# A change to a kernel

A Trainium2 kernel in Tile. Each change is traced through the code before it is run; then its result is given, and at the end why.

## The inputs

From the reference program:

~~~python
D_MODEL = 1024
BATCH = 1
SEQ = 256
DEPTH = 2
HEAD_DIM = 64
POOL_WIDTH = D_MODEL // 4
POOL_WINDOWS = (2, 4, 8, 16)
N_POOL_GROUPS = len(POOL_WINDOWS)
POOL_GROUP_DIM = POOL_WIDTH // N_POOL_GROUPS
CONV_WIDTH = (3 * D_MODEL) // 8
CONV_KERNEL = 31
SGU_WIDTH = D_MODEL - POOL_WIDTH - CONV_WIDTH
SGU_HEADS = SGU_WIDTH // HEAD_DIM
CHUNK = 128
D_MIX = POOL_WIDTH + CONV_WIDTH + SGU_WIDTH
D_IN = POOL_WIDTH + 2 * CONV_WIDTH + 2 * SGU_WIDTH
D_FF = ((8 * D_MODEL // 3 + 127) // 128) * 128
N_EXPERTS = 8
TOP_K = 2
D_FF_EXPERT = 7 * D_MODEL // 2
N_MOD = 6
EPS = 1e-6
CTX_LEN = 256
GRID_W = 64
HG_WIDTH = D_MODEL // 2
HG_DIM = 128
HG_HEADS = HG_WIDTH // HG_DIM
CHUNK_2 = 64
DA_WIDTH = D_MODEL // 4
DA_HEADS = 4
DA_V = DA_WIDTH // DA_HEADS
DA_QK = DA_V // 2
DA_QK_WIDTH = DA_HEADS * 2 * DA_QK
Q_BLOCK = 128
ROPE_THETA = 10000.0
ROPE_AXIS_DIM = DA_QK // 2
FT_WIDTH = D_MODEL // 4
FT_GROUPS = 4
MIX_WIDTH = HG_WIDTH + DA_WIDTH + FT_WIDTH
def setup_inputs(seed=0):
    out = dict(first_inputs(seed))
    for name, value in second_inputs(seed + 1).items():
        if name != "x":
            out[name + "_2"] = value
    return out
def setup_inputs(seed=0):
    import zlib
    import numpy as np
    out = dict(_drawn_inputs(seed))
    spreads = {}
    factors = {'conv_b': 5.903,
     'conv_ln_b': 4.011,
     'router_b': 4.011,
     'norm_g_2': 3.037,
     'hg_lb_logits_2': 8.0,
     'hg_onorm_2': 8.0,
     'da_subln_2': 8.0}
    for name, (base, spread) in spreads.items():
        noise = np.random.default_rng([zlib.crc32(name.encode()), seed]).standard_normal(out[name].shape)
        drawn = base * np.exp(spread * noise) if base else spread * noise
        out[name] = __import__('jax').numpy.asarray(drawn.astype(out[name].dtype))
    for name, factor in factors.items():
        out[name] = (out[name] * factor).astype(out[name].dtype)
    return out
~~~

## The kernel

This version passes the check below. Parts that the changes do not touch are left out, as marked.

~~~python
import math
from contextlib import ExitStack
import numpy as np
import concourse.bass as bass
import concourse.tile as tile
from concourse import mybir
F32 = mybir.dt.float32
F32R = mybir.dt.float32r
I32 = mybir.dt.int32
U8 = mybir.dt.uint8
AF = mybir.ActivationFunctionType
ALU = mybir.AluOpType
# ... lines 13 to 63 left out
class Task:
    def __init__(self, b, gen, res, key):
        self.b, self.gen, self.res, self.key, self.at = b, gen, res, key, None
    def step(self, n=1):
        for _ in range(n):
# ... lines 69 to 74 left out
class Builder:
    def __init__(self, tc, A, out, es, taps=None):
# ... lines 77 to 84 left out
        w = [pool(f"w{i}", n) for i, n in enumerate(W_BUFS)]
        h = [pool(f"h{i}", n) for i, n in enumerate(H_BUFS)]
        sp = [pool(f"s{i}", n) for i, n in enumerate(S_BUFS)]
        k = [pool(f"k{i}", n) for i, n in enumerate(K_BUFS)]
        g = [pool(f"g{i}", n) for i, n in enumerate(G_BUFS)]
        m = [pool(f"m{i}", n) for i, n in enumerate(M_BUFS)]
        a = [pool(f"a{i}", n, space=bass.MemoryType.PSUM) for i, n in enumerate(A_BUFS)]
        pt = [pool(f"t{i}", n, space=bass.MemoryType.PSUM) for i, n in enumerate(T_BUFS)]
        a0, a1, t0, t1, t2 = [a[0]], [a[1]], [pt[0]], [pt[1]], [pt[2]]
        s0, s1, s2, s3 = sp
        wl, hl = [w[0], w[1]] * 3 + [w[0], w[2]], [h[0], h[1]] * 2 + [h[0], h[2], h[0]]
        w1, h1, hm = [w[1]] * 3 + [w[2]], [h[1]] * 2 + [h[2]], [h[0], h[0], w[2]] + [h[0], h[0], h[2]]
# ... lines 97 to 126 left out
    def s2(self, *shape, dt=F32, pool=None):
        return self.shaped(self.tile(pool or self.R.s, 512, dt), shape)
# ... lines 129 to 138 left out
    def m1(self, w, dt=F32):
        return self.tile(self.R.m, 16, dt)[:, :w]
# ... lines 141 to 157 left out
    def tapx(self, name, xs):
        for t in range(2):
            for n in range(2):
                self.tap(f"{name}_{t}_{n}", xs[t][n])
# ... lines 162 to 170 left out
    def wparts(self, dram):
        kt, n = dram.shape[1], dram.shape[2]
        st = max(1, 1024 // n)
        for k0 in range(0, kt, st):
            ks = min(st, kt - k0)
            src = self.wload(dram[:, k0:k0 + ks])
            h, l = (self.shaped(self.htile(), (ks, n)) for _ in range(2))
            self.split(h, l, src)
            yield k0, ks, h, l
    def mm3(self, ps, lh, ll, rh, rl, first, last, start=None):
        mm = self.nc.tensor.matmul
        before = self.mark
        skip = start is not None
        i = mm(ps, lh, rh, start=start if skip else first, stop=False, skip_group_check=skip)
        if first:
# ... lines 186 to 209 left out
    def burst(self, products):
        first, *rest = products
        i = self.nc.tensor.matmul(*first[0], **first[1])
# ... lines 213 to 218 left out
    def half_rsqrt(self, h, w):
        V = self.nc.vector
        j = self.m1(w, I32)
        V.tensor_scalar(j, h.bitcast(I32), -0.5, float(0x5F3759DF - 0x400000 - 2 ** 31), op0=ALU.mult, op1=ALU.add)
        y = j.bitcast(F32)
        for _ in range(3):
            t, z = self.m1(w), self.m1(w)
# ... lines 226 to 230 left out
    def rsqrt(self, x, w, n):
        h = self.m1(w)
# ... lines 233 to 237 left out
    def rstd(self, ss):
        V, m = self.nc.vector, self.m1(8)
        h, y = m[:, 0:1], m[:, 1:2]
        V.scalar_tensor_tensor(h, ss[:, 0:1], 0.5 * EPS, ss[:, 1:2], op0=ALU.add, op1=ALU.add)
        V.tensor_scalar(y.bitcast(I32), h.bitcast(I32), -0.5, float(0x5F3759DF - 0x400000 - 2 ** 31),
# ... lines 243 to 249 left out
    def rstd_rows(self, xs):
        r = []
        for t in range(2):
            ss = self.m1(2)
# ... lines 254 to 260 left out
    def xnorm(self, xs, r, pool=None):
# ... lines 262 to 288 left out
    def norm_affine(self, xs, Aff, Bff):
        return [self.affine_split(ps, kp, Aff, Bff) for kp, ps in enumerate(self.scaled_t(xs, self.rstd_rows(xs)))]
# ... lines 291 to 377 left out
    def proj(self, *a):
        for _ in self.proj_parts(*a):
            pass
    def proj_parts(self, H, w, n, evac, kind="a"):
        ps = [self.acc(n, kind=kind) for _ in range(2)]
# ... lines 383 to 398 left out
    def ffn(self, H, gu, dn, nu, part, size=2, fine=False):
# ... lines 400 to 402 left out
        def unit(u):
            ps = [self.acc(2, 256, kind="aw") for _ in range(2)]
# ... lines 405 to 421 left out
        def down(si, n):
            sec = secs[si]
            ka, kb = 2 * sec[0], 2 * sec[-1] + 2
            ps = [self.acc(512, kind="aw") for _ in range(2)]
# ... lines 426 to 441 left out
        for kind, i in todo:
            yield from unit(i) if kind == "u" else down(*i)
            yield
    def wout(self, M, w, korder, done, both=False):
        for k in korder:
            if not isinstance(M[k], tuple):
# ... lines 448 to 451 left out
                for q, j in enumerate(ks):
# ... lines 453 to 466 left out
    def add_gated(self, xs, t, n, ps, G):
        V = self.nc.vector
        y = self.st(512)
        V.tensor_mul(y, ps, G)
        V.tensor_add(xs[t][n], y, xs[t][n])
    def mixer1(self, l, H, M):
# ... lines 473 to 484 left out
        for i in range(4):
            ps = [self.acc(256) for _ in range(2)]
# ... lines 487 to 516 left out
        def v_evac(t, ps):
            st, mv = self.m1(6), self.m1(2)
# ... lines 519 to 560 left out
        pt = [self.tp(384) for _ in range(2)]
        yn = []
        for t in range(2):
            for i in range(3):
                nc.tensor.transpose(pt[t][:, i * 128:i * 128 + 128], ys[i][:, t * 128:t * 128 + 128], idn)
            st, mv = self.m1(6), self.m1(2)
# ... lines 567 to 633 left out
    def block1_mix(self, xs, m, l):
# ... lines 635 to 638 left out
        yield from self.mixer1(l, H, M)
    def block1_out(self, xs, m, l):
        M = self.M1
        def done(n, ps):
            G = self.gate_bc(m, 2, 0, n)
            for t in range(2):
                self.add_gated(xs, t, n, ps[t], G)
        yield from self.wout(M, self.A["wout"][l], KO, done)
    def block1_ffn(self, xs, m):
# ... lines 648 to 650 left out
        G = [self.gate_bc(m, 5, 0, n) for n in range(2)]
        def part(si, nsec, t, n, ps):
            self.add_gated(xs, t, n, ps, G[n])
        yield from self.ffn(H, self.A["fgu"], self.A["fdn"], 11, part)
    def moe(self, xs, m):
# ... lines 656 to 658 left out
        keep = [self.affine_f32(ps, kp, Aff, Bff, self.xpools[0])
                for kp, ps in enumerate(self.scaled_t(xs, self.rstd_rows(xs)))]
        rw = self.pp("rw").rearrange("p (k e) -> p k e", k=8)
        rb = self.m1(8)
        nc.gpsimd.dma_start(rb, A["router_b"][0:1].to_broadcast([P, 8]))
        lg = self.m1(16).rearrange("p (t e) -> p t e", t=2)
# ... lines 665 to 669 left out
        self.hrow = [self.dram(T) for _ in range(2)]
# ... lines 671 to 682 left out
        def m28():
            return self.m1(16).rearrange("p (t e) -> p t e", t=2)
# ... lines 685 to 687 left out
        def top(v):
            mx = self.m1(2)
            V.tensor_reduce(mx, v, AX.X, ALU.max)
            c = m28()
            V.tensor_tensor(c, v, bc8(mx), op=ALU.is_ge)
            V.tensor_tensor(c, c, rev, op=ALU.mult)
            r = self.m1(2)
            V.tensor_reduce(r, c, AX.X, ALU.max)
            oh = m28()
            V.tensor_tensor(oh, rev, bc8(r), op=ALU.is_equal)
            return mx, oh
        m1_, oh1 = top(lg)
        l2 = m28()
        V.scalar_tensor_tensor(l2, oh1, -3.0e38, lg, op0=ALU.mult, op1=ALU.add)
        m2_, oh2 = top(l2)
        d = self.m1(2)
        V.tensor_sub(d, m2_, m1_)
        e2 = self.m1(2)
        S.activation(e2, d, AF.Exp)
        w1, w2 = self.m1(2), self.m1(2)
        V.tensor_scalar(w1, e2, 1.0, None, op0=ALU.add)
        V.reciprocal(w1, w1)
        V.tensor_mul(w2, e2, w1)
        cp = self.cp
        cw = cp.tile([P, 2, 8], F32, name="cw")
        sel = cp.tile([P, 2, 8], F32, name="sel")
        pos = cp.tile([P, 2, 8], F32, name="pos")
        t1 = m28()
        V.tensor_tensor(t1, oh1, bc8(w1), op=ALU.mult)
        V.tensor_tensor(cw, oh2, bc8(w2), op=ALU.mult)
        V.tensor_add(cw, cw, t1)
        V.tensor_add(sel, oh1, oh2)
        tri = self.cc("tri")
        pc = self.ms(8)
        for t in range(2):
            nc.tensor.matmul(pc, ones, sel[:, t], start=t == 0, stop=t == 1)
        n8 = self.m1(8)
        V.scalar_tensor_tensor(n8, pc, 8.0, self.cc("rev8"), op0=ALU.mult, op1=ALU.subtract)
        cnt8 = self.m1(8)
        V.tensor_copy(cnt8, pc)
        for t in range(2):
            ps = self.ms(8)
            if t:
                nc.tensor.matmul(ps, ones, sel[:, 0], start=True, stop=False)
            nc.tensor.matmul(ps, tri, sel[:, t], start=t == 0, stop=True)
            V.scalar_tensor_tensor(pos[:, t], ps, 1.0, sel[:, t], op0=ALU.add, op1=ALU.mult)
        V.tensor_scalar(pos, pos, 1.0, None, op0=ALU.subtract)
        b8 = [P, 8, 8]
        less = self.g1(64).rearrange("p (a b) -> p a b", a=8)
        V.tensor_tensor(less, n8[:, None, :].to_broadcast(b8), n8[:, :, None].to_broadcast(b8), op=ALU.is_lt)
        rank = self.m1(8)
        V.tensor_reduce(rank, less, AX.X, ALU.add)
        i8 = self.cc("iota")[:, 0:8]
        perm = self.g1(64).rearrange("p (a b) -> p a b", a=8)
        V.tensor_tensor(perm, rank[:, None, :].to_broadcast(b8), i8[:, :, None].to_broadcast(b8), op=ALU.is_equal)
        def ranked(out, v):
            j = self.g1(64).rearrange("p (a b) -> p a b", a=8)
            V.tensor_tensor(j, perm, v[:, None, :].to_broadcast(b8), op=ALU.mult)
            V.tensor_reduce(out, j, AX.X, ALU.add)
        eid = cp.tile([P, 8], I32, name="eid")
        f8 = self.m1(8)
        ranked(f8, i8)
        V.tensor_copy(eid, f8)
        caps = self.m1(8)
        V.memset(caps[:, 0:4], 64.0)
        V.memset(caps[:, 4:8], 128.0)
        c8 = self.m1(8)
        ranked(c8, cnt8)
        V.tensor_sub(c8, c8, caps)
        mx = self.m1(1)
        V.tensor_reduce(mx, c8, AX.X, ALU.max)
        V.tensor_scalar(mx, mx, 128.0, None, op0=ALU.add)
        cnt = cp.tile([P, 1], I32, name="cnt")
        V.tensor_copy(cnt, mx)
        pos_r = cp.tile([P, 2, 8], F32, name="pos_r")
        cwt = cp.tile([P, 2, 8, 2], F32, name="cwt")
        for t in range(2):
            ranked(pos_r[:, t], pos[:, t])
            ranked(cwt[:, t, :, 0], cw[:, t])
            V.tensor_copy(cwt[:, t, :, 1], self.cc("tok1")[:, t:t + 1].to_broadcast([P, 8]))
        self.tap("cw", cw)
        self.tap("pos", pos)
        G = [self.gate_bc(m, 5, 0, n) for n in range(2)]
        G2 = self.s2(512)
        for n in range(2):
# ... lines 773 to 778 stand in the diff
        nmax = nc.values_load(cnt[0:1, 0:1], min_val=0, max_val=512)
        with self.tc.If(nmax > 128):
            r, self.R = self.R, self.R0
# ... lines 782 to 792 stand in the diff
        for t in range(2):
            o = Dt[:, t]
            if width == 64:
                o = o.rearrange("p (a b) -> p a b", a=2)
                i0 = self.cc("iota")[:, None, 0:64].to_broadcast([P, 2, 64])
            V.tensor_scalar(o, i0, pos[:, t, r:r + 1], None, op0=ALU.is_equal)
# ... lines 799 to 809 stand in the diff
        for t in range(2):
            self.nc.vector.tensor_scalar(DT[:, t], self.cc("iota"), w[:, 1 + t:2 + t], None, op0=ALU.is_equal)
    def fetch(self, out, n, idx):
        self.nc.gpsimd.indirect_dma_start(
            out=out, out_offset=None, in_=self.hrow[n][:, :],
            in_offset=bass.IndirectOffsetOnAxis(ap=idx[:out.shape[0]], axis=0))
    def overflow(self, eids, pos, cwt, G, xs):
        nc = self.nc
        V, S, idn = nc.vector, nc.scalar, self.cc("ident")
        for r in range(8):
            gu, dn = self.expert("mgu", eids[r]), self.expert("mdn", eids[r])
            mt = self.shaped(self.htile(), (8, 128))
            DT, act = mt[:, 2:4], mt[:, 4:8]
            w, idx = self.slots(pos, cwt, r, 128, mt[:, 0:2])
            self.rows_at(DT, w)
            Xg = self.wtile()
            Xh, Xl = (self.shaped(self.tile(self.R.turn("w"), 1024, F32R), (8, 128)) for _ in range(2))
            for n in range(2):
                self.fetch(Xg[:, n * 512:n * 512 + 512], n, idx)
                ps = self.tp(4, 128)
                for q in range(4):
                    nc.tensor.transpose(ps[:, q], Xg[:, n * 512 + q * 128:n * 512 + q * 128 + 128], idn)
                self.split(Xh[:, 4 * n:4 * n + 4], Xl[:, 4 * n:4 * n + 4], ps)
            pn = [self.acc(512) for _ in range(2)]
            for u in range(14):
                ps = self.tp(512)
                for pc in range(2):
                    for k0, ks, h, l in self.wparts(gu(u, slice(None), slice(pc * 4, pc * 4 + 4))):
                        for q in range(ks):
                            k = pc * 4 + k0 + q
                            self.mm3(ps, Xh[:, k], Xl[:, k], h[:, q], l[:, q], k == 0, k == 7)
                a = self.glu_evac(ps)
                pt = self.tp(2, 128)
                for q in range(2):
                    nc.tensor.transpose(pt[:, q], a[:, q * 128:q * 128 + 128], idn)
                self.split(act[:, 0:2], act[:, 2:4], pt)
                for q, _, h, l in self.wparts(dn(slice(None), slice(2 * u, 2 * u + 2))):
                    k = 2 * u + q
                    for n in range(2):
                        sl = slice(n * 512, n * 512 + 512)
                        self.mm3(pn[n], act[:, q], act[:, 2 + q], h[:, 0, sl], l[:, 0, sl], k == 0, k == 27)
            for n in range(2):
                yy = self.shaped(self.htile(), (2, 512))
                y = self.tile(self.R.turn("w"), 1024)[:, :512]
                self.scatter(pn[n], w[:, 0:1], G[n], y, yy[:, 0], yy[:, 1], DT, xs, n)
    def scatter(self, pn, ws, G, y, yh, yl, DT, xs, n):
        nc = self.nc
        nc.vector.scalar_tensor_tensor(y, pn, ws, G, op0=ALU.mult, op1=ALU.mult)
        self.split(yh, yl, y)
        for t in range(2):
            ps = self.ms(512)
# ... lines 861 to 873 stand in the diff
            if r == 4:
                yield "alone"
            X, DT, ws = nxt
            steps = self.expert64(eids[r], X) if r < 4 else self.expert128(eids[r], X)
            for at in steps:
                if at == "next":
                    if r < 7:
                        nxt = ready(r + 1)
                elif at is None:
                    yield
                else:
                    pn = at
            if r < 4:
                y = self.s2(512)
                self.nc.vector.scalar_tensor_tensor(y, pn, ws, G2, op0=ALU.mult, op1=ALU.mult)
                for t in range(2):
                    for n in range(2):
                        ps, sl = self.ms(512), slice(64 * n, 64 * n + 64)
                        self.nc.tensor.matmul(ps, DT[sl, t], y[sl], start=True, stop=True)
                        self.nc.vector.tensor_add(xs[t][n], ps, xs[t][n])
            else:
                for n in range(2):
# ... lines 896 to 906 stand in the diff
        self.nc.scalar.copy(X, ps)
        return X
    def inputs128(self, idx):
        X = []
        for n in range(2):
            g = self.s2(512)
            self.fetch(g, n, idx)
            ps = self.transpose4(g, 4)
            hh, hl = (self.s2(4, 128, dt=F32R, pool=self.xpools[0]) for _ in range(2))
            self.split(hh, hl, ps)
            X += [(hh[:, q], hl[:, q]) for q in range(4)]
        return X
    def expert64(self, reg, X):
        nc = self.nc
        gu, dn = self.expert("mgu", reg), self.expert("mdn", reg)
        act, pn = {}, []
        def units(p):
            ps = self.acc(512)
            for c in range(2):
                todo = []
                for k0 in (4 * c, 4 * c + 2):
                    w = [self.wload(gu(2 * p + g, slice(None), slice(k0, k0 + 2))) for g in range(2)]
                    todo += [((ps[64 * g:64 * g + 64], X[:, k0 + j], w[g][:, j]),
                              dict(start=k0 + j == 0, stop=k0 + j == 7)) for j in range(2) for g in range(2)]
                self.burst(todo)
                if c == 0:
                    yield
            act[p] = self.glu_evac(ps)
        def turn(p):
            a, pt = act[p], self.tp(2, 128)
            with self.tc.issue_after(self.last.ins):
                for q in range(2):
                    nc.tensor.transpose(pt[:, q], a[:, q * 128:q * 128 + 128], self.cc("ident"))
            act[p] = self.g1().rearrange("p (a b) -> p a b", a=2)
            nc.scalar.copy(act[p], pt)
        def down(p):
            if not pn:
                pn.append(self.acc(512, kind="aw"))
            todo = []
            for i in range(4):
                g, q = divmod(i, 2)
                k = 4 * p + i
                w = self.wload(dn(slice(None), slice(k, k + 1)))
                todo += [((pn[0][64 * n:64 * n + 64], act[p][:, q, 64 * g:64 * g + 64], w[:, 0, n * 512:n * 512 + 512]),
                          dict(start=k == 0, stop=k == 27)) for n in range(2)]
            self.burst(todo)
        for p in range(7):
            yield from units(p)
            yield
            if p:
                down(p - 1)
                turn(p)
                yield
            else:
                turn(0)
            if p == 3:
                yield "next"
        down(6)
        yield pn[0]
    def expert128(self, reg, X):
        nc = self.nc
        idn = self.cc("ident")
        gu, dn = self.expert("mgu", reg), self.expert("mdn", reg)
        act, pn = {}, []
        def unit(u):
            ps = self.acc(512)
            for pc in range(2):
                for k0, ks, h, l in self.wparts(gu(u, slice(None), slice(pc * 4, pc * 4 + 4))):
                    for q in range(ks):
                        k = pc * 4 + k0 + q
                        self.mm3(ps, *X[k], h[:, q], l[:, q], k == 0, k == 7)
            a = self.glu_evac(ps)
            if u % 2 == 0:
                act[u // 2] = (self.sa(4, 128, dt=F32R), self.sa(4, 128, dt=F32R))
            ah, al = act[u // 2]
            pt = self.tp(2, 128)
            for q in range(2):
                nc.tensor.transpose(pt[:, q], a[:, q * 128:q * 128 + 128], idn)
            o = 2 * (u % 2)
            self.split(ah[:, o:o + 2], al[:, o:o + 2], pt)
        def down(p):
            if not pn:
                pn.extend(self.acc(512, kind="aw") for _ in range(2))
            ah, al = act[p]
            for k1 in (0, 2):
                for q, _, h, l in self.wparts(dn(slice(None), slice(4 * p + k1, 4 * p + k1 + 2))):
# ... lines 993 to 1015 left out
        xs = []
# ... lines 1017 to 1030 left out
    def build(self):
# ... lines 1032 to 1034 left out
        xs = self.load_x(A["x"])
# ... lines 1036 to 1048 left out
        G2, G3 = [task(self.gemv_layer(m2[l], A, "mod", l, grow(l)), self.R1, k)
                  for l, k in ((0, "fill"), (1, "lead"))]
        self.plan(xs, m, m2, sh, task, G0, G1, G2, G3)
# ... lines 1052 to 1054 left out
    def plan(self, xs, m, m2, sh, task, G0, G1, G2, G3):
# ... lines 1056 to 1062 left out
        G2.step(4)
# ... lines 1064 to 1068 left out
        for _ in range(8):
            B.step()
            G2.step()
        weave(B, (G2, 1), (G1, 1), label="ffn")
        G1.run()
        G2.run()
# ... lines 1075 to 1128 left out
    def ctx_stream(self, m2, sh):
        xc = self.load_x(self.A["ctx"])
        yield from self.stream2(xc, m2[0], 0, 1, sh[0], "ctx")
    def ctx_keys(self, m2, sh):
# ... lines 1133 to 1135 left out
        yield from self.mixer2(1, H, sh[1], None, "keys")
    def lat_stream(self, xs, m, l, sh):
        yield from self.stream2(xs, m, l, 0, sh, "lat")
# ... lines 1139 to 1147 left out
    def stream2(self, xs, m, l, i, shared, kind):
        A = self.A
# ... lines 1150 to 1153 left out
        yield from self.mixer2(l, H, shared, M, kind)
        yield "mixed"
        res = [xs]
        ss = self.m1(4).rearrange("p (t n) -> p t n", t=2)
        yg = [[None, None], [None, None]]
        def gated(t, n, y, G):
            self.sumsq(y, ss[:, t, n:n + 1])
            yg[t][n] = self.st(512)
            self.nc.vector.tensor_mul(yg[t][n], y, G)
        def done(n, ps):
            G = self.gate_bc(m, 2, i, n)
            for t in range(2):
                gated(t, n, ps[t], G)
# ... lines 1167 to 1170 left out
        yield from self.wout(M, A["wout2"][l], KO2, done, kind == "lat")
        xs = res[0]
# ... lines 1173 to 1175 left out
        ss = self.m1(4).rearrange("p (t n) -> p t n", t=2)
        ys = [[None, None], [None, None]]
        G = {}
        def part(si, nsec, t, n, ps):
# ... lines 1180 to 1184 left out
            if si == nsec - 1:
                if t == 0:
                    G[n] = self.gate_bc(m, 5, i, n)
                gated(t, n, ys[t][n], G[n])
        yield "normed"
        yield from self.ffn(H, A["f2gu"][l], A["f2dn"][l], 11, part, fine=kind == "ctx")
# ... lines 1191 to 1216 left out
    def mixer2(self, l, H, sh, M, kind):
# ... lines 1218 to 1276 left out
        on = []
# ... lines 1278 to 1320 left out
        def keys():
            KT.extend(self.sb(512) for _ in range(2))
# ... lines 1323 to 1335 left out
            sh.KT = [self.dram(P, 256) for _ in range(2)]
            sh.dv = [self.dram(P, 256) for _ in range(2)]
# ... lines 1338 to 1363 left out
        if lat:
# ... lines 1365 to 1372 left out
            def dense():
                for c, ev in ((3, ev_v), (4, ev_g)):
                    yield from self.proj_parts(H, w2[c], 512, ev)
# ... lines 1376 to 1391 left out
            for _ in attn:
                pass
            assert out
            for _ in dense:
                pass
            yield from out
            return
        else:
# ... lines 1400 to 1406 left out
            yield from attn
# ... lines 1408 to 1423 left out
        yield from self.rec_out(qT, v, gn, sh, M, lat, r)
# ... lines 1425 to 1449 left out
    def rec_levels(self, lf, qT, kT, lat):
# ... lines 1451 to 1453 left out
        for t in range(2):
# ... lines 1455 to 1467 left out
            if lat:
                pe = self.acc(4, 128, kind="e")
                pat = self.pat(t, 8 if t == 0 else 4)
                for h in range(4):
                    for i, x in enumerate(ls[t]):
# ... lines 1473 to 1475 left out
            for g in range(2):
# ... lines 1477 to 1479 left out
                for d in range(2):
                    E.append([])
                    for l0 in (0, 2):
                        e = self.wtile().rearrange("p (l h t) -> p l h t", l=2, h=4)
                        rhs = self.pat(d, i0 + l0, 2)
                        for h0 in (0, 2):
                            pe = self.acc(2, 2, 128, kind="e")
                            for h in range(2):
                                for i, x in enumerate(ls[d]):
# ... lines 1489 to 1493 left out
                for li, hb in enumerate(names):
# ... lines 1495 to 1522 left out
    def rec_out(self, qT, v, gn, sh, M, lat, parts):
# ... lines 1524 to 1542 left out
        ss = self.m1(8)
        for t in range(2):
            ps = self.acc(4, 128, kind="sc")
            for h in range(4):
                terms = [(Sd[t], v[t].rearrange("p (a b) -> p a b", a=4)),
                         (Sx[t], v[1 - t].rearrange("p (a b) -> p a b", a=4))] + inter[t]
                for i, (x, y) in enumerate(terms):
# ... lines 1550 to 1552 left out
            V.tensor_reduce(ss[:, t * 4:t * 4 + 4], sq, AX.X, ALU.add)
# ... lines 1554 to 1604 left out
    def diff_attn(self, l, qd, KT, vals, M, nk, lam_init, lat):
# ... lines 1606 to 1614 left out
        dots = self.m1(2)
        V.tensor_reduce(dots, pr.rearrange("p (a b) -> p a b", a=2), AX.X, ALU.add)
        S.activation(dots, dots, AF.Exp)
        lam = self.m1(1)
# ... lines 1619 to 1623 left out
        for qt in range(2):
            y = self.g1()
            for h in range(4):
                ps_, sums = [], self.m1(2)
                pq = [self.acc(nk, kind="sc") for _ in range(2)]
# ... lines 1629 to 1636 left out
                for mm_ in range(2):
                    ps = pq[mm_]
                    mx = self.m1(1)
                    V.tensor_reduce(mx, ps, AX.X, ALU.max, negate=True)
# ... lines 1641 to 1643 left out
                r = self.m1(2)
# ... lines 1645 to 1658 left out
            ss = self.m1(4)
            V.tensor_reduce(ss, sq.rearrange("p (a b) -> p a b", a=4), AX.X, ALU.add)
# ... lines 1661 to 1683 left out
def _constants():
# ... lines 1685 to 1703 left out
    for j, h in enumerate(LEVELS):
# ... lines 1705 to 1723 left out
    for g, w in enumerate((2, 4, 8, 16)):
# ... lines 1725 to 1811 left out
def _program(nc, shapes, taps=()):
    A = {}
    for name, (shape, dt) in shapes.items():
        A[name] = nc.dram_tensor(f"in_{name}_dram", shape, mybir.dt.from_np(dt), kind="ExternalInput").ap()
# ... lines 1816 to 1822 left out
def kernel(**inputs):
    import concourse.bacc as bacc
    from concourse.bass_utils import run_bass_kernel_spmd as run
# ... lines 1826 to 1830 left out
~~~

## The check

Each version is built for the chip and then run in the instruction-level simulator with its race detector on. The run must end, and the outputs must be finite and agree with the reference within bounds. A version can fail by a data race, a semaphore race, a deadlock, NaN or inf, wrong values, a read of memory that it has not written, or a refusal by the build. The simulator fills memory that was never written with NaN and refuses most reads of bytes that still belong to an earlier tile. Tile gives a tile its slot at its first write; tiles of one tag take their slots in the order in which the code first writes them, while other ready work may be reordered; a deadlock over slots is found when the kernel is built. The race detector takes semaphore waits and drains, with what follows from them, as order. Queue order serves between TensorE's matmuls and transposes, except in the row-tile case below; on another engine it does not order a compute instruction's write after an earlier compute instruction's read, whatever the distance. It also counts as data races, when nothing orders them, two engines on one PSUM bank and 32-partition quadrant, reads included; two matmuls from different row tiles of one tiling mode into one bank and quadrant; and two Pool instructions in which different Q7 cores both read or both write the same 16 partitions, the cores being counted from each operand's start partition. A wait on an engine's compute instruction covers its earlier compute instructions. Most reads of SBUF or PSUM bytes last written under another tensor's name are refused, padding included.

## Change 1, to the kernel above

~~~diff
--- before.py
+++ after.py
@@ -773,6 +773,8 @@
             self.late(nc.gpsimd.dma_start(G2[64 * n:64 * n + 64], m.gates[5, n][0:1].to_broadcast([64, 512])))
         pos2 = pos
         V.tensor_tensor(pos2, pos_r, caps[:, None, :].to_broadcast([P, 2, 8]), op=ALU.subtract)
+        w0, idx0 = self.slots(pos_r, cwt, 0, 64, out=(sel[:, 0, 0:3], sel[:, 1, 0:1].bitcast(I32)))
+        first = w0, self.gathered(idx0)
         _, eids = nc.values_load_multi_w_load_instructions(
             eid[0:1, 0:8], engines=(mybir.EngineType.SP,), min_val=0, max_val=7,
             skip_runtime_bounds_check_because="the experts' numbers in another order")
@@ -782,11 +784,11 @@
             self.overflow(eids, pos2, cwt, G, xs)
             self.R = r
         yield
-        yield from self.experts(eids, pos_r, cwt, G, G2, xs)
+        yield from self.experts(eids, pos_r, cwt, G, G2, xs, first)
     def expert(self, name, reg):
         w = self.A[name]
         return lambda *i: w[(bass.ds(reg, 1), *i)].rearrange("o p k n -> (o p) k n")
-    def slots(self, pos, cwt, r, width, Dt=None):
+    def slots(self, pos, cwt, r, width, Dt=None, out=None):
         nc, V = self.nc, self.nc.vector
         Dt = self.s2(2, 128) if Dt is None else Dt
         i0 = self.cc("iota")[:, 0:width]
@@ -799,11 +801,10 @@
         pw = self.tp(2)
         for t in range(2):
             nc.tensor.matmul(pw, Dt[:, t].bitcast(F32), cwt[:, t, r], start=t == 0, stop=t == 1)
-        w = self.m1(3)
+        w, idx = out or (self.m1(3), self.m1(1, I32))
         V.tensor_copy(w[:, 0:1], pw[:, 0:1])
         V.tensor_scalar(w[:, 1:2], pw[:, 1:2], 1.0, None, op0=ALU.subtract)
         V.tensor_scalar(w[:, 2:3], pw[:, 1:2], 129.0, None, op0=ALU.subtract)
-        idx = self.m1(1, I32)
         V.tensor_scalar(idx, pw[:, 1:2], 1.0, 0.0, op0=ALU.subtract, op1=ALU.max)
         return w, idx
     def rows_at(self, DT, w):
@@ -861,13 +862,14 @@
             nc.tensor.matmul(ps, DT[:, t], yh, start=True, stop=False)
             nc.tensor.matmul(ps, DT[:, t], yl, start=False, stop=True)
             nc.vector.tensor_add(xs[t][n], ps, xs[t][n])
-    def experts(self, eids, pos, cwt, G, G2, xs):
+    def experts(self, eids, pos, cwt, G, G2, xs, first):
         def ready(r):
             small = r < 4
-            w, idx = self.slots(pos, cwt, r, 64 if small else 128)
+            w, idx = (first[0], None) if r == 0 else self.slots(pos, cwt, r, 64 if small else 128)
             DT = self.s2(2, 128, dt=F32 if small else F32R)
             self.rows_at(DT, w)
-            return (self.inputs64 if small else self.inputs128)(idx), DT, w[:, 0:1]
+            X = self.inputs64(first[1] if r == 0 else self.gathered(idx)) if small else self.inputs128(idx)
+            return X, DT, w[:, 0:1]
         nxt = ready(0)
         yield
         for r in range(8):
@@ -896,11 +898,14 @@
                     yh, yl = self.st(512, dt=F32R), self.st(512, dt=F32R)
                     self.scatter(pn[n], ws, G[n], self.s2(512), yh, yl, DT, xs, n)
             yield
-    def inputs64(self, idx):
+    def gathered(self, idx):
+        gs = [self.s2(512)[:64] for _ in range(2)]
+        for n, g in enumerate(gs):
+            self.fetch(g, n, idx)
+        return gs
+    def inputs64(self, gs):
         ps = self.tp(8, 64)
-        for n in range(2):
-            g = self.s2(512)[:64]
-            self.fetch(g, n, idx)
+        for n, g in enumerate(gs):
             for q in range(4):
                 self.nc.tensor.transpose(ps[:, 4 * n + q], g[:, q * 128:q * 128 + 128], self.cc("ident")[:64, :64])
         X = self.s2(8, 64, pool=self.xpools[0])
~~~

### Trace

1. The hunks in the diff's order.
 - `moe`: before `values_load_multi_w_load_instructions`, adds `self.slots(pos_r, cwt, 0, 64, out=...)` with outputs inside `sel`, then `self.gathered(idx0)`. Touches `sel`, one s-pool `Dt`, one `tp` PSUM tile, two s-pool gather tiles and reads of `self.hrow`.
 - `moe` end: passes `first` to `experts`.
 - `slots`: takes `out`; `w` and `idx` come from it or from two `m1` tiles.
 - `experts`/`ready`: for r = 0 uses `first`; for r = 1..3 calls `gathered(idx)`, then `inputs64`; for r = 4..7 `inputs128(idx)`.
 - `inputs64` splits: `gathered` makes both 64-row tiles and issues both fetches, then `inputs64` transposes them.

2. Shapes and types of the outputs. `sel` is `cp.tile([P, 2, 8], F32)`. `sel[:, 0, 0:3]` is [128, 3], row elements 0..2. `sel[:, 1, 0:1].bitcast(I32)` is [128, 1], row element 8, byte 32, a multiple of 4. The two do not overlap. `V.tensor_scalar(idx, ...)` writes int32 there, and `fetch` reads `idx[:out.shape[0]]`, that is `idx[:64]`, as the offset AP. The previous operand was also a [128, 1] I32 slice of a larger row. A 4-byte view of a 4-byte tensor under the same name raises no naming fault.

3. Is `sel` still needed when it is overwritten? Its readers are `matmul(pc, ones, sel[:, t])`, `matmul(ps, ones, sel[:, 0])`, `matmul(ps, tri, sel[:, t])` and the `scalar_tensor_tensor(pos[:, t], ps, 1.0, sel[:, t])`. All are above the new call. After those readers, the printed lines (`ranked` on `pos`, `cw`, `cnt8`, `i8`) never name `sel`, nor do `overflow` or `experts`. The gap before the hunk holds the G2 load loop, only partly printed. No later reader of the old contents appears.

4. Is the overwrite ordered? VectorE writes bytes that PE and VectorE read earlier. `pos[:, t]` depends on `ps`, which the `tri` matmuls wrote. `pos_r` depends on `pos`, `Dt` on `pos_r`, `pw` on `Dt`, and the first write to `sel` reads `pw`. A wait for `pw` on PE covers the earlier PE instructions, so the PE readers are done. The VectorE reader produces `pos`, and VectorE must finish the chain `pos` → `pos_r` → `Dt` before PE can start `pw`; the wait for PE therefore carries that back to VectorE. Both read-then-write pairs are ordered by data alone, besides the edges that Tile records. That closes the race.

5. Are the inputs written in time? `pos_r` and `cwt[:, t, :, 0]` are filled by `ranked` in the `for t` loop, and `cwt[:, t, :, 1]` by `tensor_copy`; all precede the hunk. `caps` is not an input of `slots`. `pos2 = pos` is written from `pos_r`, so `pos_r` keeps its values. The call uses `pos_r` and r = 0 at width 64, exactly as `ready(0)` did through `pos`.

6. Are gather indices in range? A slot that no token fills gives `pw[:, 1] = 0`; `subtract 1.0`, `max 0.0` yields 0. A filled one gives token + 1 − 1. `V.tensor_scalar(idx, ...)` covers all 128 partitions and 64 are used. `self.hrow` is created at `self.hrow = [self.dram(T) for _ in range(2)]`; its stores fall in lines left out just after, before the call. The passing `overflow` fetches it in the If that follows the new call, so the data is traced earlier than both uses, and the gather reads a tracked DRAM tile.

7. The `out or (...)` expression. With `out` a non-empty tuple, no `m1` is made. Without it, `w` is written first (three writes), then `idx`, as before, so the first-write order in the m tag is unchanged for r ≥ 1. For r = 0 two m tiles disappear. Had `w0` stayed in `m1`, it would have pinned a rotating slot across the If; `sel` avoids that.

8. Slots in the s pool for r = 0. Old first-write order: `G2`, `Dt`, `DT`, g0, g1. New: `G2`, `Dt`, g0, g1, then the If, then `DT`. `Dt`'s readers, two `pw` matmuls, come before the If, so it frees there. Written before the If and read after it: `G[0]`, `G[1]`, `G2`, g0 and g1, where previously only `G[0]`, `G[1]` and `G2` were. Could the block inside the If need an s slot that g0 or g1 holds? That could be a deadlock, if g0's transposes had to come after the If.
 - `moe` sets the resources for `overflow` with `self.R = self.R0`, and the `slots` call in `overflow` passes `mt[:, 0:2]` as `Dt`.
 - Its `Xg`, `Xh`, `Xl` and `y` come from w tiles, `mt` and `yy` from `htile`.
 - `scatter` takes `y`, `yh`, `yl` as arguments and PSUM from `ms`.
 - `glu_evac` and `split` are left out, so whether they take s tiles, and from which pool, is not printed. The counts `S_BUFS` are not printed either.
 The printed part takes no s tile in the If; the rest stays open.

9. After the If, `DT` wants a slot. If the pool is full, it waits for g0 or g1. Their readers are `transpose(ps[:, 4 * n + q], g[...])`, which need the fetched rows, `ident` and a `tp` slot, not `DT`. So PE can proceed and free them; no cycle follows from `DT` and the gathers. At the `yield` other tasks may take s or `tp` tiles; they meet two more held slots, freed likewise by independent transposes.

10. r = 1, a middle trip. Order `Dt`, `DT`, g0, g1, as before. The change is that g1's fetch stands ahead of g0's transposes. If g1 must reuse g0's slot, g0's four transposes still depend only on g0 and `ps`, so they run first; the Pool queue waiting on g1 does not hold PE. r = 3 is the last small trip and is the same; r = 4 takes `inputs128(idx)` with a real `idx`. Only r = 0 has `idx` None, and that trip uses `first[1]`.

11. Correctness of the transposes. `g` is [64, 512], `q` 0..3, `ps[:, 4 * n + q]` with n 0..1 covers 0..7 of `tp(8, 64)`: 512 fp32, one bank. Unchanged. `fetch` writes all 64 rows before the read.

12. `w` lives in `sel` until expert 0's `scalar_tensor_tensor(y, pn, ws, G2, ...)` with `ws = w[:, 0:1]`. No printed line rewrites `sel` after the hunk, and `cp` gives it its own name, so the weight survives the If and the yields. `rows_at(DT, w)` reads columns 1 and 2, both written.

13. Pool neighbours. The new indirect gathers follow the `G2` loads on the Pool queue. The Trainium skill's DMA page says two DMAs on one queue are not ordered, but their destinations differ (`G2` against g0, g1), and the dependence on `idx` is a semaphore wait. The gather completes against a full count before the transposes, across the If as `G2`'s loads already do.

14. Weighing. The riskiest new access is the write into `sel`, closed by the `pw` chain in step 4. The remaining exposure is the pair of s slots held across the If in step 8; `overflow` visibly takes its buffers from w and h tiles. No certain fault follows from the printed lines, so the forecast is that the version passes, with a slot deadlock as the main alternative.

Verdict before the run: it passes the check (chance of passing: 77 in 100).

### Result

The version passed the check.

## Why change 1 passed

A near version deadlocked:

~~~text
DeadlockException: Deadlock detected!
Tile k0t6725_27278 (needed by I-27279, InstDMACopy from kernel.py::1615) is waiting for a slot of tag 'k0' of pool 'k0' (bufs=4); all of that tag's slots are held by k0t6510_26322, k0t6511_26326, k0t6545_26460, k0t6546_26462.
Tile m0t1743_8404 (needed by I-8397, BassTileConditionalBlock from kernel.py::782) is waiting for a slot of tag 'm0' of pool 'm0' (bufs=8); only 1 of that tag's slots is held (by m0t1737_8352), but this control-flow block can't start until as many are free as its body uses.
[cut]
~~~

From that version to this one:

~~~diff
--- before.py
+++ after.py
@@ -774,5 +774,5 @@
         pos2 = pos
         V.tensor_tensor(pos2, pos_r, caps[:, None, :].to_broadcast([P, 2, 8]), op=ALU.subtract)
-        w0, idx0 = self.slots(pos_r, cwt, 0, 64)
+        w0, idx0 = self.slots(pos_r, cwt, 0, 64, out=(sel[:, 0, 0:3], sel[:, 1, 0:1].bitcast(I32)))
         first = w0, self.gathered(idx0)
         _, eids = nc.values_load_multi_w_load_instructions(
@@ -789,5 +789,5 @@
         w = self.A[name]
         return lambda *i: w[(bass.ds(reg, 1), *i)].rearrange("o p k n -> (o p) k n")
-    def slots(self, pos, cwt, r, width, Dt=None):
+    def slots(self, pos, cwt, r, width, Dt=None, out=None):
         nc, V = self.nc, self.nc.vector
         Dt = self.s2(2, 128) if Dt is None else Dt
@@ -802,9 +802,8 @@
         for t in range(2):
             nc.tensor.matmul(pw, Dt[:, t].bitcast(F32), cwt[:, t, r], start=t == 0, stop=t == 1)
-        w = self.m1(3)
+        w, idx = out or (self.m1(3), self.m1(1, I32))
         V.tensor_copy(w[:, 0:1], pw[:, 0:1])
         V.tensor_scalar(w[:, 1:2], pw[:, 1:2], 1.0, None, op0=ALU.subtract)
         V.tensor_scalar(w[:, 2:3], pw[:, 1:2], 129.0, None, op0=ALU.subtract)
-        idx = self.m1(1, I32)
         V.tensor_scalar(idx, pw[:, 1:2], 1.0, 0.0, op0=ALU.subtract, op1=ALU.max)
         return w, idx
~~~

The change is most exposed at what stays live across `with self.tc.If(nmax > 128)`. `w0` is written before the block and read after it, by `rows_at(DT, w)` and as `ws` for expert 0.

In the near version `w0` came from `w = self.m1(3)`. The message says the conditional block waits for a slot of `m0` (bufs=8), with only 1 held, by m0t1737_8352, because it cannot start until as many are free as its body uses. One held of eight blocks it, so the body needs all eight. The printed body fits: `overflow` calls `slots` for eight `r`, and each call takes two `m1` tiles. The held tile is `w0`: the diff that passed takes only `w` and `idx` out of `m1`, and `idx0` has its last reader in the gathers before the block. `w0` frees only after the block, and the block waits for it. The `k0` line is likely a consequence.

`out=(sel[:, 0, 0:3], sel[:, 1, 0:1].bitcast(I32))` with `w, idx = out or ...` puts both values in `sel`, a named `cp` tile whose old contents are no longer read by printed lines. No `m0` slot is then held across the block. The deciding rule, all of the body's slots free at the block's start, comes from the message.

On a chip. No chip run of this version is shown, and a pass in the simulator leaves that open.

The trace in hindsight. The forecast was right. Step 7 decided it: had `w0` stayed in `m1` it "would have pinned a rotating slot across the If", which is the near version's deadlock. One detail is false: step 3 calls the `G2` load loop before the hunk only partly printed, but its `for n in range(2):` stands in the kernel and its body, line 773, in the diff, so no gap is there. The conclusion of step 3 is not affected. Step 14 nevertheless ranks the write into `sel` as riskiest, where the near run shows the `m0` slot was. Step 7 did not count the body's sixteen `m1` requests against the pool. Step 8 rested on left-out lines (`glu_evac`, `split`, `S_BUFS`), and step 6 on left-out stores to `hrow` and the `tok1` constant. The pass settles the doubt of step 8: the two gather tiles held across the block cause no deadlock in the build. It also shows that the simulator accepted the reuse of `sel`.

To carry over. When work is moved ahead of a Tile `If`, list each tile written before it and read after it, and check that its pool still has as many free slots as the block's body takes for its own tiles; a value that must outlive the block can sit in a named tile whose old contents are dead.
